# A change to a kernel

A Trainium2 kernel in Tile for eight cores. Each change is traced through the code before it is run; then its result is given, and at the end why.

## The inputs

From the reference program:

~~~python
D_MODEL = 2048
BATCH = 1
SEQ = 256
DEPTH = 1
CHUNK = 64
D_PLE = 256
FOX_HEAD_DIM = 64
FOX_WIDTH = D_MODEL // 2
FOX_HEADS = FOX_WIDTH // FOX_HEAD_DIM
Q_BLOCK = 128
SSD_HEAD_DIM = 64
SSD_WIDTH = D_MODEL // 2
SSD_HEADS = SSD_WIDTH // SSD_HEAD_DIM
SSD_GROUPS = 2
SSD_STATE = 128
SSD_CONV = 4
SSD_CONV_DIM = SSD_WIDTH + 2 * SSD_GROUPS * SSD_STATE
MIX_WIDTH = FOX_WIDTH + SSD_WIDTH
IN_SPLITS = [
    FOX_WIDTH,
    FOX_WIDTH,
    FOX_WIDTH,
    FOX_HEADS,
    SSD_WIDTH,
    SSD_GROUPS * SSD_STATE,
    SSD_GROUPS * SSD_STATE,
    SSD_WIDTH,
    SSD_HEADS,
]
IN_COLS = int(sum(IN_SPLITS))
D_FF = 5632
FFN_CONV = 3
EPS = 1e-6
kernel_name = "hybrid_fox_ssd_convffn_ple"
_drawn_inputs = setup_float32
def setup_float32(seed: int = 0) -> dict:
    key = jax.random.key(0)
    ks = jax.random.split(key, 24)
    f32 = jnp.float32
    def nrm(k, shape, scale):
        return jax.random.normal(k, shape, f32) * scale
    def gain(k, shape):
        return 1.0 + 0.05 * jax.random.normal(k, shape, f32)
    dt0 = jnp.exp(jax.random.uniform(ks[8], (DEPTH, SSD_HEADS), f32,
                                     np.log(1e-3).astype(np.float32), np.log(1e-1).astype(np.float32)))
    dt_bias = dt0 + jnp.log(-jnp.expm1(-dt0))
    return {
        "x": jax.random.normal(ks[0], (BATCH, SEQ, D_MODEL), f32),
        "p": jax.random.normal(ks[1], (DEPTH, BATCH, SEQ, D_PLE), f32),
        "mix_norm_w": gain(ks[2], (DEPTH, D_MODEL)),
        "w_in": nrm(ks[3], (DEPTH, D_MODEL, IN_COLS), D_MODEL ** -0.5),
        "fox_forget_bias": jax.random.uniform(ks[4], (DEPTH, FOX_HEADS), f32, 1.0, 4.0),
        "ssd_conv_w": nrm(ks[5], (DEPTH, SSD_CONV, SSD_CONV_DIM), SSD_CONV ** -0.5),
        "ssd_conv_b": nrm(ks[6], (DEPTH, SSD_CONV_DIM), 0.02),
        "ssd_dt_bias": dt_bias,
        "ssd_A_log": jnp.log(jax.random.uniform(ks[7], (DEPTH, SSD_HEADS), f32, 1.0, 16.0)),
        "ssd_D": gain(ks[9], (DEPTH, SSD_HEADS)),
        "ssd_norm_w": gain(ks[10], (DEPTH, SSD_WIDTH)),
        "w_out": nrm(ks[11], (DEPTH, MIX_WIDTH, D_MODEL), MIX_WIDTH ** -0.5),
        "ffn_norm_w": gain(ks[12], (DEPTH, D_MODEL)),
        "w_gate_up": nrm(ks[13], (DEPTH, D_MODEL, 2 * D_FF), D_MODEL ** -0.5),
        "ffn_conv_w": nrm(ks[14], (DEPTH, FFN_CONV, D_FF), FFN_CONV ** -0.5),
        "ffn_conv_b": nrm(ks[15], (DEPTH, D_FF), 0.02),
        "w_down": nrm(ks[16], (DEPTH, D_FF, D_MODEL), D_FF ** -0.5),
        "ple_norm_w": gain(ks[17], (DEPTH, D_MODEL)),
        "w_ple_gate": nrm(ks[18], (DEPTH, D_MODEL, D_MODEL), D_MODEL ** -0.5),
        "w_ple_proj": nrm(ks[19], (DEPTH, D_PLE, D_MODEL), D_PLE ** -0.5),
        "final_norm_w": gain(ks[20], (D_MODEL,)),
    }
def setup_float32(seed=0):
    import zlib
    import numpy as np
    out = dict(_drawn_inputs(seed))
    spreads = {}
    factors = {'ssd_conv_b': 3.428, 'ffn_conv_b': 6.964, 'ple_norm_w': 8.0}
    for name, (base, spread) in spreads.items():
        noise = np.random.default_rng([zlib.crc32(name.encode()), seed]).standard_normal(out[name].shape)
        drawn = base * np.exp(spread * noise) if base else spread * noise
        out[name] = __import__('jax').numpy.asarray(drawn.astype(out[name].dtype))
    for name, factor in factors.items():
        out[name] = (out[name] * factor).astype(out[name].dtype)
    return out
def setup_inputs():
    return {k: jnp.asarray(v).astype(jnp.bfloat16) for k, v in setup_float32(0).items()}
~~~

## The kernel

This version passes the check below. Parts that the changes do not touch are left out, as marked.

~~~python
from contextlib import ExitStack
from concourse import mybir
import concourse.bass as bass
ALU = mybir.AluOpType
AF = mybir.ActivationFunctionType
AX = mybir.AxisListType
AXES = ("core_a", "core_b", "hbm")
EPS = 1e-6
NEG = -1e30
DEPTH = 4
CS = (0, 128, 384)
def input_shard_spec():
    return {
        "fox_forget_bias": (None, AXES),
        "ssd_dt_bias": (None, AXES),
        "ssd_A_log": (None, AXES),
        "ssd_D": (None, AXES),
        "ssd_norm_w": (None, AXES),
        "w_out": (None, None, AXES),
        "ffn_norm_w": (None, AXES),
        "ffn_conv_w": (None, None, AXES),
        "ffn_conv_b": (None, AXES),
# ... lines 23 to 28 left out
class VF:
    def __init__(self, f):
        self.f = f
        self.b = f[:].bitcast(mybir.dt.bfloat16)
    def __getitem__(self, i):
        return self.b[i]
def kernel(tc, ins, outs):
    nc = tc.nc
    bf = mybir.dt.bfloat16
    f32 = mybir.dt.float32
    out = outs[0]
    V, S, G, T = nc.vector, nc.scalar, nc.gpsimd, nc.tensor
# ... lines 41 to 46 left out
    rot = (pid + 1) & 3
    src = pid // 2
    srcr = (src + 3) & 3
    groups = [list(range(8))]
    with tc.sbuf_pool(name="w", bufs=1) as W, tc.sbuf_pool(name="wk", bufs=2) as K2, \
            tc.sbuf_pool(name="wk1", bufs=1) as K1, \
            tc.psum_pool(name="mm", bufs=5) as PM, tc.psum_pool(name="mx", bufs=3) as PX, ExitStack() as es:
        ee = ExitStack()
        E = ee.enter_context(tc.sbuf_pool(name="early", bufs=1))
        win = ins["w_in"][0].rearrange("(k p) c -> p k c", p=128)
        xv = ins["x"][0].rearrange("(t p) d -> p t d", p=128)
        xt = E.tile([128, 2, 2048], bf, name="xt")
        nc.sync.dma_start(out=xt[:, 0, :], in_=xv[:, 0, :])
        pr = W.tile([18, 128], bf, name="pr")
        S.dma_start(out=pr[0:16, :], in_=ins["mix_norm_w"][0].rearrange("(a b) -> a b", b=128))
        wfd = E.tile([128, 2, 32], bf, name="wfd")
        xo = W.tile([128, 2, 256], bf, name="xo")
        def const(name, dt, base, fill, pattern, cm, op):
            c = W.tile([128, 128], dt, name=name)
            G.memset(c[:], base)
            G.affine_select(out=c[:], in_=c[:], pattern=pattern, compare_op=op, fill=fill, base=0,
                            channel_multiplier=cm)
            return c
        idb = const("idb", bf, 0.0, 1.0, [[-1, 128]], 1, ALU.not_equal)
        mhalf = W.tile([128, 1], f32, name="mhalf")
        G.memset(mhalf[:], -0.5)
        idf = const("idf", f32, 0.0, 1.0, [[-1, 128]], 1, ALU.not_equal)
        wrm = W.tile([128, 512], bf, name="wrm")
        V.memset(wrm[:], 0.0)
        cbz = W.tile([128, 512], bf, name="cbz")
        V.memset(cbz[:], 0.0)
        on_h = W.tile([128, 128], bf, name="on_h")
        V.memset(on_h[:], 0.5)
        hp = W.tile([128, 4, 2], bf, name="hp")
        cvr = E.tile([4, 512], bf, name="cvr")
        pr2 = W.tile([5, 128], bf, name="pr2")
# ... lines 83 to 85 left out
        fcr = E.tile([4, 768], bf, name="fcr")
        cw = ins["ssd_conv_w"][0]
        cb = ins["ssd_conv_b"]
        wi = [E.tile([128, 16, 256], bf, name="wi%d" % i) for i in range(3)]
        offs = (pid * 256 + 3088, pid * 256, rot * 256 + grp * (4624 - 2048) + 2048)
        chain = []
        def wload(out, in_):
            d = nc.sync.dma_start(out=out, in_=in_)
            if len(chain) >= DEPTH:
                tc.add_manual_dep(d.ins, chain[-DEPTH].ins.name,
                                  mybir.DependencyInfo(mybir.DependencyClass.Sync, mybir.DependencyReason.DATA), reason="prefetch depth")
            chain.append(d)
        def wi_load(i, a, b):
            wload(wi[i][:, a:b, :], win[:, a:b, bass.ds(offs[i], 256)])
        wi_load(0, 0, 8)
        nc.sync.dma_start(out=xt[:, 1, :], in_=xv[:, 1, :])
        nc.sync.dma_start(out=xo[:], in_=xv[:, :, bass.ds(pid * 256, 256)])
        nc.sync.dma_start(out=pr[16:18, :], in_=ins["mix_norm_w"][0, bass.ds(pid * 256, 256)].rearrange("(a b) -> a b", b=128))
        wrow = ins["w_in"][0, bass.ds(pid * 256, 256), :].rearrange("(k p) c -> p k c", p=128)
        nc.sync.dma_start(out=wfd[:, :, 0:16], in_=wrow[:, :, 3072:3088])
        nc.sync.dma_start(out=wfd[:, :, 16:32], in_=wrow[:, :, 5648:5664])
        wi_load(0, 8, 16)
        for a, m, o in ((0, 128, pid * 128), (128, 384, grp * 128 + 1024)):
            nc.sync.dma_start(out=cvr[:, a:a + m], in_=cw[:, bass.ds(o, m)])
        wi_load(1, 0, 8)
        for a, m, o in ((0, 128, pid * 128), (128, 384, grp * 128 + 1024)):
            nc.sync.dma_start(out=cbz[0:1, a:a + m], in_=cb[:, bass.ds(o, m)])
        for i, p in enumerate(("fox_forget_bias", "ssd_dt_bias", "ssd_A_log", "ssd_D")):
            nc.sync.dma_start(out=hp[:, i, :], in_=ins[p][0].partition_broadcast(128))
        wi_load(1, 8, 16)
        wi_load(2, 0, 8)
        wi_load(2, 8, 16)
        nc.sync.dma_start(out=fcr[0:3, 0:704], in_=ins["ffn_conv_w"][0])
        nc.sync.dma_start(out=fcr[3:4, 0:704], in_=ins["ffn_conv_b"][0:1, :])
        wo = W.tile([128, 16, 256], bf, name="wo")
# ... lines 121 to 123 left out
        wgu = W.tile([128, 16, 2, 704], bf, name="wgu")
        wguv = ins["w_gate_up"][0].rearrange("(k p) c -> p k c", p=128)
        for a, b in ((0, 384), (384, 704)):
            for g in range(2):
                for c in range(0, 16, 2):
                    wload(wgu[:, c:c + 2, g, a:b], wguv[:, c:c + 2, bass.ds(pid * 704 + (g * 5632 + a), b - a)])
        wd = W.tile([128, 8, 6, 256], bf, name="wd")
        V.memset(wd[64:128, :, 5, :], 0.0)
# ... lines 132 to 136 left out
        pt = W.tile([128, 2, 256], bf, name="pt")
        wload(pt[:], ins["p"][0, 0].rearrange("(t p) d -> p t d", p=128))
        wpp = W.tile([128, 2, 256], bf, name="wpp")
        wload(wpp[:], ins["w_ple_proj"][0].rearrange("(k p) c -> p k c", p=128))
        fnb = W.tile([128, 256], bf, name="fnb")
# ... lines 142 to 146 left out
        oc2 = W.tile([128, 1], bf, name="oc2")
        V.memset(oc2[:], 1.0 / 2048)
        oc4 = W.tile([128, 1], bf, name="oc4")
        V.memset(oc4[:], 4.0 / 2048)
        oc1 = W.tile([128, 1], bf, name="oc1")
        V.memset(oc1[:], 1.0 / 1024)
        uc = E.tile([128, 3, 259], bf, name="uc")
        V.memset(uc[:, :, 0:3], 0.0)
        gs = W.tile([128, 6, 258], bf, name="gs")
        V.memset(gs[:], 0.0)
        es.enter_context(tc.manual_schedule(engines={mybir.EngineType.PE, mybir.EngineType.DVE, mybir.EngineType.Activation,
                                             mybir.EngineType.Pool}))
        def warm(n):
            ps = PM.tile([128, 512], f32, name="pm")
            for i in range(n):
                T.matmul(ps[:], wrm[:, 0:128], wrm[:], start=True, stop=True)
        warm(7)
        prT = W.tile([128, 32], f32, name="prT")
        mixw, mixo, ffw, plw, sdw = prT[:, 0:16], prT[:, 16:18], prT[:, 18:20], prT[:, 20:22], prT[:, 22:23]
        def mix_cols():
            ps = PX.tile([128, 32], bf, name="px")
            T.transpose(ps[:, 0:16], pr[0:16, :], idb[0:16, 0:16])
            V.tensor_copy(prT[:, 0:16], ps[:, 0:16])
        def mixo_cols():
            ps = PX.tile([128, 32], bf, name="px")
            T.transpose(ps[:, 0:18], pr[:], idb[0:18, 0:18])
            V.tensor_copy(mixo, ps[:, 16:18])
        ssq = W.tile([128, 2], f32, name="ssq")
        rsc = W.tile([128, 2], f32, name="rsc")
        hT = E.tile([128, 16, 256], bf, name="hT")
        rsb = W.tile([128, 2, 128], f32, name="rsb")
        junk = E.tile([128, 2048], bf, name="junk")
        def xprep(t):
            tsl = slice(t * 128, t * 128 + 128)
            for g in range(4):
                ps = PM.tile([128, 4, 128], bf, name="pm")
                for k in range(4):
                    kk = 4 * g + k
                    T.transpose(ps[:, k, :], xt[:, t, kk * 128:(kk + 1) * 128], idb[:])
                V.tensor_tensor(out=hT[:, 4 * g:4 * g + 4, tsl], in0=ps[:],
                                in1=mixw[:, 4 * g:4 * g + 4].unsqueeze(2).to_broadcast([128, 4, 128]), op=ALU.mult)
            S.activation(junk[:], xt[:, t, :], AF.Square, accum_out=ssq[:, t:t + 1])
            V.tensor_scalar(ssq[:, t:t + 1], ssq[:, t:t + 1], 1.0 / 2048, EPS, ALU.mult, ALU.add)
            G.tensor_tensor(out=rsc[:, t:t + 1], in0=ssq[:, t:t + 1], in1=mhalf[:], op=ALU.pow)
        def xstat(t):
            ps = PX.tile([128, 128], f32, name="px")
            T.matmul(ps[:], rsc[:, t:t + 1].to_broadcast([128, 128]), idf[:], start=True, stop=True)
            S.copy(rsb[:, t, :], ps[:])
        def rs(t, n):
            return rsb[:, t, :].unsqueeze(1).to_broadcast([128, n, 128])
        z4 = W.tile([128, 2, 4], f32, name="z4")
        cat = W.tile([128, 2, 6], f32, name="cat")
        chl = W.tile([128, 2, 2, 6], bf, name="chl")
        sp, dA = cat[:, :, 0:4], cat[:, :, 4:6]
        e4 = W.tile([128, 2, 4], f32, name="e4")
        Ah = W.tile([128, 2], f32, name="Ah")
        hb = hp[:, 0:2, :].rearrange("p a b -> p (a b)")
        xoT = W.tile([128, 2, 256], bf, name="xoT")
        wfs = E.tile([128, 2, 32], bf, name="wfs")
        sF = E.tile([128, 8, 2, 4], f32, name="sF")
        rxF = E.tile([128, 8, 8], f32, name="rxF")
        z8 = W.tile([128, 2, 4], f32, name="z8")
        def alltoall(dst, src, stream):
            with tc.collective(replica_groups=groups, shared_outs=[dst], sems=1, stream=stream) as cc:
                (recv,) = cc.sems
                inc = cc.remote_dma_broadcast_einops(dst, src, remote_sem=recv, rearrange="R P S F -> S P R F")
                cc.wait_inc(recv, inc, acquire=[dst])
        def gates_mm():
            mixo_cols()
            ps = PX.tile([128, 2, 256], bf, name="px")
            for j in range(2):
                for t in range(2):
                    T.transpose(ps[:, j, t * 128:t * 128 + 128], xo[:, t, j * 128:j * 128 + 128], idb[:])
            S.copy(xoT[:], ps[:])
            V.tensor_tensor(out=wfs[:], in0=wfd[:], in1=mixo.unsqueeze(2).to_broadcast([128, 2, 32]), op=ALU.mult)
            pf = PX.tile([128, 2, 32], f32, name="px")
            for t in range(2):
                for j in range(2):
                    T.matmul(pf[:, t, :], xoT[:, j, t * 128:t * 128 + 128], wfs[:, j, :], start=(j == 0), stop=(j == 1))
            for c in (0, 2):
                V.tensor_copy(sF[:, :, :, c:c + 2].rearrange("p d t c -> p t d c"),
                              pf[:, :, 8 * c:8 * c + 16].rearrange("p t (d c) -> p t d c", c=2))
            alltoall(rxF[:], sF[:].rearrange("p d t c -> p d (t c)"), "f")
        def gates_a():
            V.tensor_reduce(z8[:].rearrange("p t c -> p (t c)"), rxF[:].rearrange("p r f -> p f r"), AX.X, ALU.add)
            for t in range(2):
                V.scalar_tensor_tensor(z4[:, t, :], z8[:, t, :], rsc[:, t:t + 1], hb, ALU.mult, ALU.add)
            V.tensor_scalar(z4[:, :, 0:2], z4[:, :, 0:2], -1.0, None, ALU.mult)
            V.scalar_tensor_tensor(e4[:], z4[:], -1.0, z4[:], ALU.mult, ALU.max)
            S.activation(e4[:], e4[:], AF.Exp, scale=-1.0)
            S.activation(Ah[:], hp[:, 2, :], AF.Exp)
            S.activation(e4[:], e4[:], AF.Ln, bias=1.0)
        def gates_b():
            V.scalar_tensor_tensor(sp, z4[:], 0.0, e4[:], ALU.max, ALU.add)
            for t in range(2):
                V.scalar_tensor_tensor(dA[:, t, :], sp[:, t, 2:4], -1.0, Ah[:], ALU.mult, ALU.mult)
            V.tensor_copy(chl[:, 0, :, :], cat[:])
            V.tensor_tensor(out=chl[:, 1, :, :], in0=cat[:], in1=chl[:, 0, :, :], op=ALU.subtract)
        def cum(dst, t, c, m, start, stop):
            for i in range(2):
                T.matmul(dst, chl[:, i, t, c:c + 1].to_broadcast([128, 128]), m[:], start=start and i == 0,
                         stop=stop and i == 1)
        cvc = W.tile([128, 3, 4], f32, name="cvc")
        cdg = E.tile([128, 3, 4, 128], bf, name="cdg")
        dcl = W.tile([128, 1], f32, name="dcl")
        ddg = E.tile([128, 128], bf, name="ddg")
        def ssd_params():
            ps = PX.tile([128, 32], bf, name="px")
            T.transpose(ps[:, 0:5], pr2[:], idb[0:5, 0:5])
            V.tensor_copy(prT[:, 18:23], ps[:, 0:5])
            ps = PX.tile([128, 3, 4], bf, name="px")
            for i in range(3):
                T.transpose(ps[:, i, :], cvr[:, CS[i]:CS[i] + 128], idb[0:4, 0:4])
            V.tensor_scalar(cvc[:], ps[:], 0.5, None, ALU.mult)
            for i in range(3):
                for k in range(4):
                    if k < 2:
                        S.activation(cdg[:, i, k, :], idb[:], AF.Copy, scale=cvc[:, i, k:k + 1])
                    else:
                        V.tensor_scalar(cdg[:, i, k, :], idb[:], cvc[:, i, k:k + 1], None, ALU.mult)
        def skip_diag():
            V.tensor_copy(dcl[0:64, :], hp[0:64, 3, 0:1])
            V.tensor_copy(dcl[64:128, :], hp[64:128, 3, 1:2])
            V.tensor_scalar(ddg[:], idb[:], dcl[:], None, ALU.mult)
        qT = E.tile([128, 2, 256], bf, name="qT")
        V.memset(qT[:], 0.0)
        kT = E.tile([128, 256], bf, name="kT")
        vn = E.tile([128, 2, 192], bf, name="vn")
        V.memset(vn[:, :, 64:128], 0.0)
        zT = E.tile([128, 256], bf, name="zT")
        vT = E.tile([128, 256], bf, name="vT")
        def ends(ap):
            return ap.rearrange("p (a b) -> p a b", a=3)[:, 0:3:2, :]
        sA = xt[:].rearrange("p t d -> p (t d)")[:, 0:3584].rearrange("p (s f) -> p s f", s=14)
        sB = junk[:].rearrange("p (s f) -> p s f", s=8)
        rxA = E.tile([128, 8, 256], bf, name="rxA")
        rxB = E.tile([128, 8, 256], bf, name="rxB")
        def rs2(n):
            return rsb[:].rearrange("p t f -> p (t f)").unsqueeze(1).to_broadcast([128, n, 256])
        pA = []
        def proj_a(t, ks):
            if not pA:
                pA.extend(PM.tile([128, 256], f32, name="pm") for e in range(2))
            for k in range(*ks):
                for e in range(2):
                    T.matmul(pA[e][:, t * 128:t * 128 + 128], wi[0][:, k, e * 128:e * 128 + 128],
                             hT[:, k, t * 128:t * 128 + 128], start=(k == 0), stop=(k == 15))
        def send_a():
            xc = E.tile([128, 2, 256], bf, name="xc")
            for e, o in ((0, slot_a), (1, slot_a1)):
                V.tensor_tensor(out=xc[:, e:e + 1, :], in0=pA[e][:].unsqueeze(1), in1=rs2(1), op=ALU.mult)
                V.tensor_copy(sA[:, bass.ds(o, 4), :], xc[:, e:e + 1, :].to_broadcast([128, 4, 256]))
            alltoall(rxA[:], sA[:, 0:8, :], "xa")
        def recv_a():
            V.tensor_copy(uc[:, 0:1, 3:259], rxA[:, bass.ds(src, 1), :])
            V.tensor_copy(uc[:, 1:3, 3:259], rxA[:, 4:6, :])
        def proj_b(i, hooks={}):
            n = 0
            for e in range(2):
                ps = PM.tile([128, 256], f32, name="pm")
                for k in range(16):
                    T.matmul(ps[:], wi[i][:, k, e * 128:e * 128 + 128], hT[:, k, :], start=(k == 0), stop=(k == 15))
                    n += 1
                    if n in hooks:
                        hooks[n]()
                V.tensor_tensor(out=sB[:, bass.ds((slot_b if i == 1 else rot * 2) + e, 1), :],
                                in0=ps[:].unsqueeze(1), in1=rs2(1), op=ALU.mult)
        def recv_b():
            for h in range(2):
                hs = slice(64 * h, 64 * h + 64)
                V.tensor_scalar(qT[hs, h:h + 1, :], rxB[hs, bass.ds(src, 1), :], 0.125, None, ALU.mult)
            V.tensor_copy(kT[:].unsqueeze(1), rxB[:, bass.ds(src + 4, 1), :])
            S.copy(zT[:].unsqueeze(1), rxB[:, bass.ds(srcr + 4, 1), :])
            S.copy(vT[:].unsqueeze(1), rxB[:, bass.ds(srcr, 1), :])
        def v_tok():
            ps = PX.tile([128, 2, 128], bf, name="px")
            for t in range(2):
                T.transpose(ps[:, t, :], vT[:, t * 128:t * 128 + 128], idb[:])
            for t in range(2):
                V.tensor_copy(ends(vn[:, t, :]), ps[:, t, :].rearrange("p (a b) -> p a b", a=2))
        xbc = E.tile([128, 3, 256], bf, name="xbc")
        xn = E.tile([128, 2, 192], bf, name="xn")
        V.memset(xn[:, :, 64:128], 0.0)
        pay = [VF(W.tile([128, 129], f32, name="pay%d" % t)) for t in range(2)]
        yev = [VF(W.tile([128, 8, 129], f32, name="yev%d" % t)) for t in range(2)]
        def bcol(ap):
            return ap.to_broadcast([128, 128])
        pes = {}
        def fox_s(t):
            nk = t + 1
            sc = PX.tile([128, 2, 256], f32, name="px")
            for h in range(2):
                T.matmul(sc[:, h, 0:128 * nk], qT[:, h, t * 128:t * 128 + 128], kT[:, 0:128 * nk], start=True, stop=False)
                cum(sc[:, h, t * 128:t * 128 + 128], t, h, tri, False, False)
                if t == 1:
                    cum(sc[:, h, 0:128], 0, h, nsg, False, False)
                T.matmul(sc[:, h, t * 128:t * 128 + 128], idb[:], mkq[:], start=False, stop=True)
            pes[t] = sc
        def fox_e(t):
            nk, sc = t + 1, pes[t]
            nm = K2.tile([128, 2], f32, name="nm")
            V.tensor_reduce(nm[:], sc[:, :, 0:128 * nk], AX.X, ALU.max, negate=True)
            pe = K2.tile([128, 2, 256], bf, name="pe")
            sm = K2.tile([128, 2], f32, name="sm")
            for h in range(2):
                S.activation(pe[:, h, 0:128 * nk], sc[:, h, 0:128 * nk], AF.Exp, bias=nm[:, h:h + 1],
                             accum_out=sm[:, h:h + 1])
            V.reciprocal(sm[:], sm[:])
            for h in range(2):
                V.tensor_scalar(pe[:, h, 0:128 * nk], pe[:, h, 0:128 * nk], sm[:, h:h + 1], None, ALU.mult)
            pes[t] = pe
        def fox_t(t):
            nk, pe = t + 1, pes[t]
            pT = PX.tile([128, 2, 2, 128], bf, name="px")
            for h in range(2):
                for b in range(nk):
                    T.transpose(pT[:, h, b, :], pe[:, h, b * 128:(b + 1) * 128], idb[:])
            pes[t] = pT
        def fox_v(t):
            nk, pT = t + 1, pes[t]
            pTs = K1.tile([128, 2, 2, 128], bf, name="pTs")
            V.tensor_copy(pTs[:, :, 0:nk, :], pT[:, :, 0:nk, :])
            yp = PX.tile([128, 128], f32, name="px")
            for h in range(2):
                for b in range(nk):
                    T.matmul(yp[:], vn[:, b, 64 * h:64 * h + 128], pTs[:, h, b, :], start=(h == 0 and b == 0),
                             stop=(h == 1 and b == nk - 1))
            S.copy(pay[t][:, 0:128], yp[:])
        def conv(t):
            tsl = slice(t * 128, t * 128 + 128)
            cv = PX.tile([128, 3, 128], f32, name="px")
            for i in range(3):
                for k in range(4):
                    T.matmul(cv[:, i, :], cdg[:, i, k, :], uc[:, i, t * 128 + k:t * 128 + k + 128], start=(k == 0), stop=False)
                T.matmul(cv[:, i, :], cbz[:, CS[i]:CS[i] + 128], on_h[:], start=False, stop=True)
            th = K2.tile([128, 3, 128], f32, name="th")
            S.activation(th[:], cv[:], AF.Tanh)
            V.scalar_tensor_tensor(xbc[:, :, tsl], th[:], 1.0, cv[:], ALU.add, ALU.mult)
        sst = ({}, {})
        def decay(t):
            ab = PX.tile([128, 4, 128], f32, name="px")
            for h in range(2):
                cum(ab[:, h, :], t, 4 + h, tri, True, False)
                T.matmul(ab[:, h, :], idb[:], mkl[:], start=False, stop=True)
                if t == 1:
                    cum(ab[:, 2 + h, :], t, 4 + h, tri, True, True)
            cl = PX.tile([128, 2, 2], f32, name="px")
            for i in range(2):
                T.matmul(cl[:, 0, :], tri[:], chl[:, i, t, 4:6], start=(i == 0), stop=(i == 1))
            if t == 1:
                for i in range(2):
                    T.matmul(cl[:, 1, :], nsg[:], chl[:, i, 0, 4:6], start=(i == 0), stop=(i == 1))
            na = K2.tile([128, 2, 2], f32, name="na")
            V.tensor_scalar(na[:, 0:t + 1, :], cl[:, 0:t + 1, :], -1.0, None, ALU.mult)
            de = K1.tile([128, 4, 128], f32, name="de")
            for h in range(2):
                S.activation(de[:, h, :], ab[:, h, :], AF.Exp, bias=na[:, 0, h:h + 1])
                if t == 1:
                    S.activation(de[:, 2 + h, :], ab[:, 2 + h, :], AF.Exp, bias=na[:, 1, h:h + 1])
            sst[t]['de'] = de
        def zgate(t):
            tsl = slice(t * 128, t * 128 + 128)
            tz = K2.tile([128, 128], f32, name="tz")
            S.activation(tz[:], zT[:, tsl], AF.Tanh, scale=0.5)
            V.scalar_tensor_tensor(tz[:], tz[:], 1.0, zT[:, tsl], ALU.add, ALU.mult)
            sst[t]['tz'] = tz
        def ssd_a(t):
            tsl = slice(t * 128, t * 128 + 128)
            de = sst[t]['de']
            gp = PX.tile([128, 2, 128], f32, name="px")
            T.matmul(gp[:, 0, :], xbc[:, 1, tsl], xbc[:, 2, tsl], start=True, stop=True)
            if t == 1:
                T.matmul(gp[:, 1, :], xbc[:, 1, 0:128], xbc[:, 2, tsl], start=True, stop=True)
            xp = PX.tile([128, 128], bf, name="px")
            T.transpose(xp[:], xbc[:, 0, tsl], idb[:])
            V.tensor_copy(ends(xn[:, t, :]), xp[:].rearrange("p (a b) -> p a b", a=2))
            wm = E.tile([128, 2 + 2 * t, 128], bf, name="wm%d" % t)
            for h in range(2):
                V.scalar_tensor_tensor(wm[:, h, :], de[:, h, :], sp[:, t, 2 + h:3 + h], gp[:, 0, :], ALU.mult, ALU.mult)
                if t == 1:
                    V.scalar_tensor_tensor(wm[:, 2 + h, :], de[:, 2 + h, :], sp[:, 0, 2 + h:3 + h], gp[:, 1, :],
                                           ALU.mult, ALU.mult)
            sst[t]['wm'] = wm
        def ssd_b(t):
            tsl = slice(t * 128, t * 128 + 128)
            tz, wm = sst[t]['tz'], sst[t]['wm']
            yp = PX.tile([128, 128], f32, name="px")
            T.matmul(yp[:], ddg[:], xbc[:, 0, tsl], start=True, stop=False)
            for h in range(2):
                hs = slice(64 * h, 64 * h + 128)
                if t == 1:
                    T.matmul(yp[:], xn[:, 0, hs], wm[:, 2 + h, :], start=False, stop=False)
                T.matmul(yp[:], xn[:, t, hs], wm[:, h, :], start=False, stop=(h == 1))
            yg = K2.tile([128, 128], f32, name="yg")
            V.scalar_tensor_tensor(yg[:], yp[:], 0.5, tz[:], ALU.mult, ALU.mult)
            sq = K2.tile([128, 128], bf, name="sqy")
            S.activation(sq[:], yg[:], AF.Square)
            V.tensor_scalar(pay[t][:, 128:256], yg[:], sdw, None, ALU.mult)
            sst[t]['sq'] = sq
        def ssd_c(t):
            ss = PX.tile([128, 1], f32, name="px")
            T.matmul(ss[:], sst[t]['sq'][:], oc1[:], start=True, stop=True)
            V.tensor_scalar(pay[t].f[:, 128:129], ss[:], EPS / 8, None, ALU.add)
        def gather(dst, src, t):
            with tc.collective(replica_groups=groups, shared_outs=[dst.f[:]], sems=1, stream="s%d" % t) as cc:
                (recv,) = cc.sems
                inc = cc.remote_dma_broadcast_einops(dst.f[:], src.f[:], remote_sem=recv, repeat="R p f -> S p R f")
                cc.wait_inc(recv, inc, acquire=[dst.f[:]])
        def fold(out, v):
            a = K2.tile([128, 4], f32, name="fa")
            G.tensor_tensor(out=a[:], in0=v[:, 0:4], in1=v[:, 4:8], op=ALU.add)
            b = K2.tile([128, 2], f32, name="fb")
            G.tensor_tensor(out=b[:], in0=a[:, 0:2], in1=a[:, 2:4], op=ALU.add)
            G.tensor_tensor(out=out, in0=b[:, 0:1], in1=b[:, 1:2], op=ALU.add)
        def rstd_col(ev, late=False):
            st = K2.tile([128, 1], f32, name="st")
            (V.tensor_reduce if late else fold)(st[:], ev.f[:, :, 128:129].rearrange("p r o -> p (r o)"),
                                                *((AX.X, ALU.add) if late else ()))
            G.tensor_tensor(out=st[:], in0=st[:], in1=mhalf[:], op=ALU.pow)
            return st
        def rstd_bc(st, name):
            ps = PX.tile([128, 128], f32, name="px")
            T.matmul(ps[:], bcol(st[:]), idf[:], start=True, stop=True)
            r = K2.tile([128, 128], f32, name=name)
            S.copy(r[:], ps[:])
            return r
        x1 = W.tile([128, 2, 256], f32, name="x1")
        hp1 = [VF(W.tile([128, 129], f32, name="hp1%d" % t)) for t in range(2)]
        def pay_a(dst, sq, x, w, j):
            V.tensor_scalar(dst, x, w[:, j:j + 1], None, ALU.mult)
            S.activation(sq, x, AF.Square)
        def pay_b(dst, sqs, col, scale=1.0):
            ss = PX.tile([128, 1], f32, name="px")
            for i, q in enumerate(sqs):
                T.matmul(ss[:], q, col, start=(i == 0), stop=(i == len(sqs) - 1))
            V.tensor_scalar(dst, ss[:], scale * EPS / 8, None, ALU.add)
        def out_proj(t, st):
            tsl = slice(t * 128, t * 128 + 128)
            sq = K2.tile([128, 2, 128], bf, name="sqx")
            for j in range(2):
                ps = PM.tile([128, 2, 128], f32, name="pm")
                js = slice(128 * j, 128 * j + 128)
                for k in range(8):
                    T.matmul(ps[:, 1, :], wo[:, 8 + k, js], yev[t][:, k, 128:256], start=(k == 0), stop=(k == 7))
                for k in range(8):
                    T.matmul(ps[:, 0, :], wo[:, k, js], yev[t][:, k, 0:128], start=(k == 0), stop=False)
                T.matmul(ps[:, 0, :], idb[:], xoT[:, j, tsl], start=False, stop=True)
                if j == 0:
                    r = rstd_bc(st, "rs1")
                tm = K2.tile([128, 128], f32, name="tm")
                V.tensor_tensor(out=tm[:], in0=ps[:, 1, :], in1=r[:], op=ALU.mult)
                V.tensor_tensor(out=x1[:, j, tsl], in0=ps[:, 0, :], in1=tm[:], op=ALU.add)
                pay_a(hp1[t][:, 128 * j:128 * j + 128], sq[:, j, :], x1[:, j, tsl], ffw, j)
            return lambda: pay_b(hp1[t].f[:, 128:129], [sq[:, 0, :], sq[:, 1, :]], oc2[:])
        fcc = W.tile([128, 6, 4], f32, name="fcc")
        def ffn_params():
            ps = PX.tile([128, 6, 4], bf, name="px")
            for i in range(6):
                n = 128 if i < 5 else 64
                T.transpose(ps[0:n, i, :], fcr[:, i * 128:i * 128 + n], idb[0:4, 0:4])
            V.tensor_scalar(fcc[:, 0:5, :], ps[:, 0:5, :], 0.5, None, ALU.mult)
            V.tensor_scalar(fcc[0:64, 5, :], ps[0:64, 5, :], 0.5, None, ALU.mult)
        def tail_weights():
            for g in range(2):
                V.tensor_copy(wtl[:, :, 64 * g:64 * g + 64], wgu[:, :, g, 640:704])
        def gate_up(t, g, hooks={}):
            def h(k):
                return hev[t][:, k // 2, (k % 2) * 128:(k % 2) * 128 + 128]
            gsl = slice(2 + t * 128, 130 + t * 128)
            tl = (3 * g, 3 * g + 1, 3 * g + 2)
            nu = 3 - g
            ps = PM.tile([128, 4, 128], f32, name="pm")
            for i, m in enumerate(tl):
                for k in range(16):
                    w = wgu[:, k, 0, m * 128:m * 128 + 128] if m < 5 else wtl[:, k, :]
                    T.matmul(ps[:, i, :], w, h(k), start=(k == 0), stop=(k == 15))
                if i in hooks:
                    hooks[i]()
            if g == 0:
                self_r[t] = rstd_bc(self_r[t], "rs2")
            r = self_r[t]
            def rb(n):
                return r[:].unsqueeze(1).to_broadcast([128, n, 128])
            up = K2.tile([128, 3, 128], bf, name="up")
            V.tensor_tensor(out=gs[:, tl[0]:tl[0] + nu, gsl], in0=ps[:, 0:nu, :], in1=rb(nu), op=ALU.mult)
            if g == 1:
                V.tensor_tensor(out=gs[0:64, 5, gsl], in0=ps[0:64, 2, :], in1=r[0:64, :], op=ALU.mult)
                V.tensor_tensor(out=up[0:64, 2, :], in0=ps[64:128, 2, :], in1=r[64:128, :], op=ALU.mult)
            pu = PM.tile([128, 4, 128], f32, name="pm")
            for i in range(nu):
                m = tl[i]
                for k in range(16):
                    T.matmul(pu[:, i, :], wgu[:, k, 1, m * 128:m * 128 + 128], h(k), start=(k == 0), stop=(k == 15))
            cv = K2.tile([128, 3, 128], f32, name="cvf")
            for i, m in enumerate(tl):
                n = 128 if m < 5 else 64
                o = t * 128
                S.activation(cv[0:n, i, :], gs[0:n, m, o + 2:o + 130], AF.Identity, bias=fcc[0:n, m, 3:4],
                             scale=fcc[0:n, m, 2:3])
                for k in (1, 0):
                    V.scalar_tensor_tensor(cv[0:n, i, :], gs[0:n, m, o + k:o + k + 128], fcc[0:n, m, k:k + 1],
                                           cv[0:n, i, :], ALU.mult, ALU.add)
            th = K2.tile([128, 3, 128], f32, name="thf")
            sl = K2.tile([128, 3, 128], bf, name="s1")
            for p, a, b in ([(128, 0, 3)] if g == 0 else [(128, 0, 2), (64, 2, 3)]):
                S.activation(th[0:p, a:b, :], cv[0:p, a:b, :], AF.Tanh)
                V.scalar_tensor_tensor(sl[0:p, a:b, :], th[0:p, a:b, :], 1.0, cv[0:p, a:b, :], ALU.add, ALU.mult)
            V.tensor_tensor(out=up[:, 0:nu, :], in0=pu[:, 0:nu, :], in1=rb(nu), op=ALU.mult)
            for p, a, b in ([(128, 0, 3)] if g == 0 else [(128, 0, 2), (64, 2, 3)]):
                V.tensor_tensor(out=act[t][0:p, g, a:b, :], in0=up[0:p, a:b, :], in1=sl[0:p, a:b, :], op=ALU.mult)
        self_r = {}
        def gather_act(t, g):
            with tc.collective(replica_groups=groups, shared_outs=[aev[t][g][:]], sems=1, stream="a%d" % g) as cc:
                (recv,) = cc.sems
                inc = cc.remote_dma_broadcast_einops(aev[t][g][:], act[t][:, g, :, :].rearrange("p i f -> p (i f)"),
                                                     remote_sem=recv, repeat="R p f -> S p R f")
                cc.wait_inc(recv, inc, acquire=[aev[t][g][:]])
        hp2 = VF(W.tile([128, 129], f32, name="hp2"))
        hpj = [VF(W.tile([128, 64 + j], f32, name="hpj%d" % j)) for j in range(2)]
        def down(t, j, hooks={}):
            tsl = slice(t * 128, t * 128 + 128)
            ps = PM.tile([128, 128], f32, name="pm")
# ... lines 569 to 578 left out
        def x2_tok(t):
            ps = PX.tile([128, 256], f32, name="px")
            for j in range(2):
                T.transpose(ps[:, j * 128:j * 128 + 128], x2[t][:, j, :], idf[:])
            S.copy(x2n[t][:], ps[:])
        pT = W.tile([128, 2, 256], bf, name="pT2")
        def ple_proj_a():
            ps = PX.tile([128, 2, 256], bf, name="px")
            for j in range(2):
                for t in range(2):
                    T.transpose(ps[:, j, t * 128:t * 128 + 128], pt[:, t, j * 128:j * 128 + 128], idb[:])
            V.tensor_copy(pT[:], ps[:])
        def ple_proj_b():
            for t in range(2):
                ps = PX.tile([128, 256], f32, name="px")
                for j in range(2):
                    T.matmul(ps[:], pT[:, j, t * 128:t * 128 + 128], wpp[:, j, :], start=(j == 0), stop=(j == 1))
                V.tensor_scalar(pjh[:, t, :], ps[:], 0.5, None, ALU.mult)
        pay4 = [VF(W.tile([128, 129], f32, name="pay4%d" % t)) for t in range(2)]
        def ple(t, hooks={}):
            ss = K2.tile([128, 2], f32, name="ss4")
            st = K2.tile([128, 1], f32, name="stp")
            sv = pev0.f[:, :, 128:129] if t == 0 else pevj[1].f[:, :, 64:65]
            V.tensor_reduce(st[:], sv.rearrange("p r o -> p (r o)"), AX.X, ALU.add)
            G.tensor_tensor(out=st[:], in0=st[:], in1=mhalf[:], op=ALU.pow)
            pc = [PM.tile([128, 128], f32, name="pm") for c in range(2)]
# ... lines 605 to 614 left out
            th = K1.tile([128, 256], f32, name="thp")
            x3 = K1.tile([128, 256], f32, name="x3")
            sq = K2.tile([128, 256], bf, name="sq4")
            cs = [slice(0, 128), slice(128, 256)]
            for c in range(2):
                S.activation(th[:, cs[c]], pc[c][:], AF.Tanh, scale=st[:])
            for c in range(2):
                V.scalar_tensor_tensor(th[:, cs[c]], th[:, cs[c]], 1.0, pjh[:, t, cs[c]], ALU.add, ALU.mult)
                V.tensor_tensor(out=x3[:, cs[c]], in0=th[:, cs[c]], in1=x2n[t][:, cs[c]], op=ALU.add)
                S.activation(sq[:, cs[c]], x3[:, cs[c]], AF.Square, accum_out=ss[:, c:c + 1])
            V.tensor_scalar(ss[:, 0:1], ss[:, 0:1], 1.0 / 2048, EPS / 8, ALU.mult, ALU.add)
            V.tensor_tensor(out=pay4[t][:, 0:256], in0=x3[:], in1=fnb[:], op=ALU.mult)
            V.tensor_scalar(pay4[t].f[:, 128:129], ss[:, 1:2], 1.0 / 2048, ss[:, 0:1], ALU.mult, ALU.add)
        def final(t):
            st = rstd_col(oev[t], late=True)
            ov = out[0].rearrange("(t p) (r d) -> p t r d", p=128, r=8)
            V.tensor_scalar(oev[t][:, 0:4, 0:256], oev[t][:, 0:4, 0:256], st[:], None, ALU.mult)
            S.activation(oev[t][:, 4:6, 0:256], oev[t][:, 4:6, 0:256], AF.Copy, scale=st[:])
            V.tensor_scalar(oev[t][:, 6:8, 0:256], oev[t][:, 6:8, 0:256], st[:], None, ALU.mult)
            nc.sync.dma_start(out=ov[:, t, 0:4, :], in_=oev[t][:, 0:4, 0:256])
            nc.sync.dma_start(out=ov[:, t, 4:8, :], in_=oev[t][:, 4:8, 0:256])
        hev = [VF(W.tile([128, 8, 129], f32, name="hev0"))]
        mix_cols()
        xprep(0)
        warm(3)
        proj_a(0, (0, 8))
        xprep(1)
        xstat(0)
        proj_a(0, (8, 16))
        gates_mm()
        proj_a(1, (0, 16))
        xstat(1)
        send_a()
        ssd_params()
        proj_b(1, {20: lambda: (gates_a(), skip_diag())})
        proj_b(2, {8: gates_b, 16: lambda: decay(0)})
        alltoall(rxB[:], sB, "xb")
        recv_a()
        conv(0)
        decay(1)
        ssd_a(0)
        conv(1)
        warm(4)
        recv_b()
        fox_s(0)
        fox_e(0)
        v_tok()
        zgate(0)
        ssd_b(0)
        fox_s(1)
        ssd_c(0)
        fox_t(0)
        fox_v(0)
        gather(yev[0], pay[0], 0)
        fox_e(1)
        ssd_a(1)
        zgate(1)
        fox_t(1)
        ssd_b(1)
        fox_v(1)
        ssd_c(1)
        ffn_params()
        gather(yev[1], pay[1], 1)
        warm(8)
        out_proj(0, rstd_col(yev[0]))()
        gather(hev[0], hp1[0], 0)
        out_proj(1, rstd_col(yev[1]))()
        self_r[0] = rstd_col(hev[0])
        ee.close()
        L = es.enter_context(tc.sbuf_pool(name="late", bufs=1, reuse_waits="tile"))
        hev.append(VF(L.tile([128, 8, 129], f32, name="hev1")))
        act = [L.tile([128, 2, 3, 128], bf, name="act%d" % t) for t in range(2)]
        for t in range(2):
            G.memset(act[t][64:128, 1, 2, :], 0.0)
        aev = [[L.tile([128, 8, 384], bf, name="aev%d%d" % (t, g)) for g in range(2)] for t in range(2)]
        x2 = [L.tile([128, 2, 128], f32, name="x2%d" % t) for t in range(2)]
        sq2 = L.tile([128, 2, 2, 128], bf, name="sq2")
        x2n = [L.tile([128, 256], f32, name="x2n%d" % t) for t in range(2)]
        pev0 = yev[0]
        pevj = [VF(L.tile([128, 8, 64 + j], f32, name="pevj%d" % j)) for j in range(2)]
        oev = hev
        pjh = L.tile([128, 2, 256], f32, name="pjh")
        wtl = L.tile([128, 16, 128], bf, name="wtl")
        wpg = L.tile([128, 16, 256], bf, name="wpg")
        wpgv = ins["w_ple_gate"][0].rearrange("(k p) c -> p k c", p=128)
        for h in range(8):
            wload(wpg[:, 2 * h:2 * h + 2, :], wpgv[:, 2 * h:2 * h + 2, :])
        gather(hev[1], hp1[1], 1)
        gate_up(0, 0)
        gather_act(0, 0)
        tail_weights()
        gate_up(0, 1)
        self_r[1] = rstd_col(hev[1])
        gather_act(0, 1)
        gate_up(1, 0)
# ... lines 710 to 717 left out
        pay_a(hp2[:, 128:256], sq2[:, 0, 1, :], x2[0][:, 1, :], plw, 1)
        down(1, 0, {16: lambda: pay_b(hp2.f[:, 128:129], [sq2[:, 0, 0, :], sq2[:, 0, 1, :]], oc4[:], 4.0),
                    32: lambda: x2_tok(0)})
        gather(pev0, hp2, 0)
        pay_a(hpj[0][:, 0:128], sq2[:, 1, 0, :], x2[1][:, 0, :], plw, 0)
        gather(pevj[0], hpj[0], 1)
        down(1, 1)
        pay_a(hpj[1][:, 0:128], sq2[:, 1, 1, :], x2[1][:, 1, :], plw, 1)
        ple(0, {8: lambda: pay_b(hpj[1].f[:, 64:65], [sq2[:, 1, 0, :], sq2[:, 1, 1, :]], oc4[:], 4.0)})
        gather(pevj[1], hpj[1], 2)
        x2_tok(1)
# ... lines 729 to 734 left out
~~~

## The check

Each version is built for the chip and then run in the instruction-level simulator with its race detector on. The run must end, and the outputs must be finite and agree with the reference within bounds. A version can fail by a data race, a semaphore race, a deadlock, NaN or inf, wrong values, a read of memory that it has not written, or a refusal by the build. The simulator fills memory that was never written with NaN and refuses most reads of bytes that still belong to an earlier tile. Tile gives a tile its slot at its first write; tiles of one tag take their slots in the order in which the code first writes them, while other ready work may be reordered; a deadlock over slots is found when the kernel is built.

## Change 1, to the kernel above

~~~diff
--- before.py
+++ after.py
@@ -50,7 +50,7 @@
     groups = [list(range(8))]
     with tc.sbuf_pool(name="w", bufs=1) as W, tc.sbuf_pool(name="wk", bufs=2) as K2, \
             tc.sbuf_pool(name="wk1", bufs=1) as K1, \
-            tc.psum_pool(name="mm", bufs=5) as PM, tc.psum_pool(name="mx", bufs=3) as PX, ExitStack() as es:
+            tc.psum_pool(name="mm", bufs=4) as PM, tc.psum_pool(name="mx", bufs=4) as PX, ExitStack() as es:
         ee = ExitStack()
         E = ee.enter_context(tc.sbuf_pool(name="early", bufs=1))
         win = ins["w_in"][0].rearrange("(k p) c -> p k c", p=128)
@@ -99,12 +99,12 @@
             wload(wi[i][:, a:b, :], win[:, a:b, bass.ds(offs[i], 256)])
         wi_load(0, 0, 8)
         nc.sync.dma_start(out=xt[:, 1, :], in_=xv[:, 1, :])
+        wi_load(0, 8, 16)
         nc.sync.dma_start(out=xo[:], in_=xv[:, :, bass.ds(pid * 256, 256)])
         nc.sync.dma_start(out=pr[16:18, :], in_=ins["mix_norm_w"][0, bass.ds(pid * 256, 256)].rearrange("(a b) -> a b", b=128))
         wrow = ins["w_in"][0, bass.ds(pid * 256, 256), :].rearrange("(k p) c -> p k c", p=128)
         nc.sync.dma_start(out=wfd[:, :, 0:16], in_=wrow[:, :, 3072:3088])
         nc.sync.dma_start(out=wfd[:, :, 16:32], in_=wrow[:, :, 5648:5664])
-        wi_load(0, 8, 16)
         for a, m, o in ((0, 128, pid * 128), (128, 384, grp * 128 + 1024)):
             nc.sync.dma_start(out=cvr[:, a:a + m], in_=cw[:, bass.ds(o, m)])
         wi_load(1, 0, 8)
@@ -211,7 +211,7 @@
                 (recv,) = cc.sems
                 inc = cc.remote_dma_broadcast_einops(dst, src, remote_sem=recv, rearrange="R P S F -> S P R F")
                 cc.wait_inc(recv, inc, acquire=[dst])
-        def gates_mm():
+        def gates_t():
             mixo_cols()
             ps = PX.tile([128, 2, 256], bf, name="px")
             for j in range(2):
@@ -219,6 +219,7 @@
                     T.transpose(ps[:, j, t * 128:t * 128 + 128], xo[:, t, j * 128:j * 128 + 128], idb[:])
             S.copy(xoT[:], ps[:])
             V.tensor_tensor(out=wfs[:], in0=wfd[:], in1=mixo.unsqueeze(2).to_broadcast([128, 2, 32]), op=ALU.mult)
+        def gates_mm():
             pf = PX.tile([128, 2, 32], f32, name="px")
             for t in range(2):
                 for j in range(2):
@@ -270,11 +271,8 @@
             V.tensor_scalar(ddg[:], idb[:], dcl[:], None, ALU.mult)
         qT = E.tile([128, 2, 256], bf, name="qT")
         V.memset(qT[:], 0.0)
-        kT = E.tile([128, 256], bf, name="kT")
         vn = E.tile([128, 2, 192], bf, name="vn")
         V.memset(vn[:, :, 64:128], 0.0)
-        zT = E.tile([128, 256], bf, name="zT")
-        vT = E.tile([128, 256], bf, name="vT")
         def ends(ap):
             return ap.rearrange("p (a b) -> p a b", a=3)[:, 0:3:2, :]
         sA = xt[:].rearrange("p t d -> p (t d)")[:, 0:3584].rearrange("p (s f) -> p s f", s=14)
@@ -315,15 +313,11 @@
             for h in range(2):
                 hs = slice(64 * h, 64 * h + 64)
                 V.tensor_scalar(qT[hs, h:h + 1, :], rxB[hs, bass.ds(src, 1), :], 0.125, None, ALU.mult)
-            V.tensor_copy(kT[:].unsqueeze(1), rxB[:, bass.ds(src + 4, 1), :])
-            S.copy(zT[:].unsqueeze(1), rxB[:, bass.ds(srcr + 4, 1), :])
-            S.copy(vT[:].unsqueeze(1), rxB[:, bass.ds(srcr, 1), :])
         def v_tok():
             ps = PX.tile([128, 2, 128], bf, name="px")
             for t in range(2):
-                T.transpose(ps[:, t, :], vT[:, t * 128:t * 128 + 128], idb[:])
-            for t in range(2):
-                V.tensor_copy(ends(vn[:, t, :]), ps[:, t, :].rearrange("p (a b) -> p a b", a=2))
+                T.transpose(ps[:, t:t + 1, :], rxB[:, bass.ds(srcr, 1), t * 128:t * 128 + 128], idb[:])
+            return lambda: [V.tensor_copy(ends(vn[:, t, :]), ps[:, t, :].rearrange("p (a b) -> p a b", a=2)) for t in range(2)]
         xbc = E.tile([128, 3, 256], bf, name="xbc")
         xn = E.tile([128, 2, 192], bf, name="xn")
         V.memset(xn[:, :, 64:128], 0.0)
@@ -336,7 +330,7 @@
             nk = t + 1
             sc = PX.tile([128, 2, 256], f32, name="px")
             for h in range(2):
-                T.matmul(sc[:, h, 0:128 * nk], qT[:, h, t * 128:t * 128 + 128], kT[:, 0:128 * nk], start=True, stop=False)
+                T.matmul(sc[:, h:h + 1, 0:128 * nk], qT[:, h, t * 128:t * 128 + 128], rxB[:, bass.ds(src + 4, 1), 0:128 * nk], start=True, stop=False)
                 cum(sc[:, h, t * 128:t * 128 + 128], t, h, tri, False, False)
                 if t == 1:
                     cum(sc[:, h, 0:128], 0, h, nsg, False, False)
@@ -351,6 +345,9 @@
             for h in range(2):
                 S.activation(pe[:, h, 0:128 * nk], sc[:, h, 0:128 * nk], AF.Exp, bias=nm[:, h:h + 1],
                              accum_out=sm[:, h:h + 1])
+            pes[t] = (pe, sm)
+        def fox_n(t):
+            nk, (pe, sm) = t + 1, pes[t]
             V.reciprocal(sm[:], sm[:])
             for h in range(2):
                 V.tensor_scalar(pe[:, h, 0:128 * nk], pe[:, h, 0:128 * nk], sm[:, h:h + 1], None, ALU.mult)
@@ -404,15 +401,14 @@
                 if t == 1:
                     S.activation(de[:, 2 + h, :], ab[:, 2 + h, :], AF.Exp, bias=na[:, 1, h:h + 1])
             sst[t]['de'] = de
-        def zgate(t):
+        tz = E.tile([128, 256], f32, name="tz")
+        def zgate_a():
+            S.activation(tz[:].unsqueeze(1), rxB[:, bass.ds(srcr + 4, 1), :], AF.Tanh, scale=0.5)
+        def zgate_b(t):
             tsl = slice(t * 128, t * 128 + 128)
-            tz = K2.tile([128, 128], f32, name="tz")
-            S.activation(tz[:], zT[:, tsl], AF.Tanh, scale=0.5)
-            V.scalar_tensor_tensor(tz[:], tz[:], 1.0, zT[:, tsl], ALU.add, ALU.mult)
-            sst[t]['tz'] = tz
+            V.scalar_tensor_tensor(tz[:, tsl].unsqueeze(1), tz[:, tsl].unsqueeze(1), 1.0, rxB[:, bass.ds(srcr + 4, 1), tsl], ALU.add, ALU.mult)
         def ssd_a(t):
             tsl = slice(t * 128, t * 128 + 128)
-            de = sst[t]['de']
             gp = PX.tile([128, 2, 128], f32, name="px")
             T.matmul(gp[:, 0, :], xbc[:, 1, tsl], xbc[:, 2, tsl], start=True, stop=True)
             if t == 1:
@@ -420,6 +416,9 @@
             xp = PX.tile([128, 128], bf, name="px")
             T.transpose(xp[:], xbc[:, 0, tsl], idb[:])
             V.tensor_copy(ends(xn[:, t, :]), xp[:].rearrange("p (a b) -> p a b", a=2))
+            sst[t]['gp'] = gp
+        def ssd_w(t):
+            de, gp = sst[t]['de'], sst[t]['gp']
             wm = E.tile([128, 2 + 2 * t, 128], bf, name="wm%d" % t)
             for h in range(2):
                 V.scalar_tensor_tensor(wm[:, h, :], de[:, h, :], sp[:, t, 2 + h:3 + h], gp[:, 0, :], ALU.mult, ALU.mult)
@@ -429,7 +428,7 @@
             sst[t]['wm'] = wm
         def ssd_b(t):
             tsl = slice(t * 128, t * 128 + 128)
-            tz, wm = sst[t]['tz'], sst[t]['wm']
+            wm = sst[t]['wm']
             yp = PX.tile([128, 128], f32, name="px")
             T.matmul(yp[:], ddg[:], xbc[:, 0, tsl], start=True, stop=False)
             for h in range(2):
@@ -437,8 +436,11 @@
                 if t == 1:
                     T.matmul(yp[:], xn[:, 0, hs], wm[:, 2 + h, :], start=False, stop=False)
                 T.matmul(yp[:], xn[:, t, hs], wm[:, h, :], start=False, stop=(h == 1))
+            sst[t]['yp'] = yp
+        def ssd_y(t):
+            yp = sst[t]['yp']
             yg = K2.tile([128, 128], f32, name="yg")
-            V.scalar_tensor_tensor(yg[:], yp[:], 0.5, tz[:], ALU.mult, ALU.mult)
+            V.scalar_tensor_tensor(yg[:], yp[:], 0.5, tz[:, t * 128:t * 128 + 128], ALU.mult, ALU.mult)
             sq = K2.tile([128, 128], bf, name="sqy")
             S.activation(sq[:], yg[:], AF.Square)
             V.tensor_scalar(pay[t][:, 128:256], yg[:], sdw, None, ALU.mult)
@@ -641,45 +643,55 @@
         xprep(1)
         xstat(0)
         proj_a(0, (8, 16))
+        gates_t()
+        proj_a(1, (0, 8))
+        xstat(1)
+        proj_a(1, (8, 16))
         gates_mm()
-        proj_a(1, (0, 16))
-        xstat(1)
         send_a()
         ssd_params()
-        proj_b(1, {20: lambda: (gates_a(), skip_diag())})
-        proj_b(2, {8: gates_b, 16: lambda: decay(0)})
+        proj_b(1, {24: gates_a})
+        proj_b(2, {8: lambda: (skip_diag(), recv_a()), 20: gates_b, 28: lambda: decay(0)})
         alltoall(rxB[:], sB, "xb")
-        recv_a()
         conv(0)
         decay(1)
+        conv(1)
         ssd_a(0)
-        conv(1)
-        warm(4)
+        ssd_w(0)
+        ssd_a(1)
+        warm(2)
+        ssd_b(0)
         recv_b()
         fox_s(0)
+        zgate_a()
+        vc = v_tok()
         fox_e(0)
-        v_tok()
-        zgate(0)
-        ssd_b(0)
+        zgate_b(0)
+        ssd_y(0)
+        vc()
+        fox_n(0)
         fox_s(1)
+        fox_t(0)
         ssd_c(0)
-        fox_t(0)
         fox_v(0)
         gather(yev[0], pay[0], 0)
         fox_e(1)
-        ssd_a(1)
-        zgate(1)
+        ssd_w(1)
+        ssd_b(1)
+        zgate_b(1)
+        ssd_y(1)
+        fox_n(1)
         fox_t(1)
-        ssd_b(1)
+        ssd_c(1)
         fox_v(1)
-        ssd_c(1)
         ffn_params()
+        warm(2)
+        st0 = rstd_col(yev[0])
         gather(yev[1], pay[1], 1)
-        warm(8)
-        out_proj(0, rstd_col(yev[0]))()
+        fin0 = out_proj(0, st0)
+        fin0()
         gather(hev[0], hp1[0], 0)
         out_proj(1, rstd_col(yev[1]))()
-        self_r[0] = rstd_col(hev[0])
         ee.close()
         L = es.enter_context(tc.sbuf_pool(name="late", bufs=1, reuse_waits="tile"))
         hev.append(VF(L.tile([128, 8, 129], f32, name="hev1")))
@@ -700,6 +712,7 @@
         for h in range(8):
             wload(wpg[:, 2 * h:2 * h + 2, :], wpgv[:, 2 * h:2 * h + 2, :])
         gather(hev[1], hp1[1], 1)
+        self_r[0] = rstd_col(hev[0])
         gate_up(0, 0)
         gather_act(0, 0)
         tail_weights()
~~~

### Trace

1. The diff in order:
- Pools: `mm` goes from 5 to 4 slots and `mx` from 3 to 4; 8 PSUM banks in total, as before.
- Loads: `wi_load(0, 8, 16)` moves before the `xo`, `pr[16:18]` and `wfd` loads.
- `gates_mm` splits into `gates_t` (two `px`, `xoT`, `wfs`) and `gates_mm` (`pf`, `sF`, `rxF`).
- `kT`, `zT`, `vT` and their copies go; PE, ACT and DVE read `rxB` with `bass.ds`. `v_tok` returns its copies as a closure.
- `fox_e` splits off `fox_n`; `pes[t]` holds `(pe, sm)` between them.
- `zgate` becomes `zgate_a` (whole `tz`, now an `E` tile) and `zgate_b(t)`.
- `ssd_a` splits off `ssd_w` (reads `de`, `gp`; writes `wm`); `ssd_b` splits off `ssd_y`.
- Call order: `recv_a` and `skip_diag` move into hooks of `proj_b(2)`, `conv(1)` before `ssd_a(0)`, `ssd_a(1)` early, `ssd_w(1)` late.
- `st0` is computed before `gather(yev[1], ...)`; `self_r[0]` after `gather(hev[1], ...)`.

2. PSUM pool `mm` at 4. Before `send_a`, `pA` holds 2 `pm` slots, leaving 2 for the four `pm` tiles of `xprep(1)`, each freed by its DVE multiply. `proj_b` holds one tile at a time after `pA` is consumed. `gate_up` holds `ps` and `pu`, 2 tiles. `ple` takes two `pc`; its middle lines are left out. The printed lines never need more than 4.

3. Loads. `wi_load(0, 8, 16)` remains second in `chain`, so the prefetch distances are the same. `xo` and `wfd` are still written before `gates_t` reads them. `gates_t` writes `xoT` and `wfs`; `gates_mm` reads both later. Clean.

4. `pA` accumulation. `proj_a(0, (8, 16))` ends with `stop=(k == 15)` before `proj_a(1, (0, 8))` issues `start=True` at k=0 in the same bank. The Trainium skill's PSUM page says such a start clears bits over the whole bank while leaving the data. The t=0 group is complete, so its sums remain.

5. `px` slots around the new long-lived `gp1`. Can five be live at once? In call order: `gp1` is live from `ssd_a(1)`; `xp1` goes at its copy; then `yp0` (2 live), `sc0` (3), `v_tok`'s `ps` (4). `fox_e(0)` frees `sc0`, `ssd_y(0)` frees `yp0`, `vc()` frees `ps`. Then `sc1` (2), `pT0` (3), `ss` (4), freed in `ssd_c(0)`; then `fox_v(0)`'s `yp` after `pT0` is copied. At most 4.
Would rotation rather than a free pool trap `gp1`? In the passing version `pA` sits across the four `pm` tiles of `xprep(1)` with 5 slots: rotation would give 0 to the first warm tile, 1–4 to `xprep(0)`, 0 to `warm(3)`, 1–2 to `pA`, then 3, 4, 0, 1, hitting `pA[0]` before its second half. That version passes, so slots are taken from whichever are free.

6. The other single-slot tiles in the reordered region. `de = K1.tile([128, 4, 128], f32, name="de")` is untouched, and `K1` has `bufs=1`. `decay(0)` and `decay(1)` therefore share one slot under one tag. The first write of `de1` must wait until the last reader of `de0` has finished. That reader is now the DVE instruction in `ssd_w(0)`: `V.scalar_tensor_tensor(wm[:, h, :], de[:, h, :], ...)`.

7. Is that wait met? `tc.manual_schedule` lists PE, DVE, Activation and Pool, so these keep code order. After `proj_b(2)` the calls are `conv(0)`, `decay(1)`, `conv(1)`, `ssd_a(0)`, `ssd_w(0)`.
ACT order:
- `conv(0)`: Tanh.
- `decay(1)`: `S.activation(de[:, h, :], ab[:, h, :], AF.Exp, ...)`, first write of `de1`.
- `conv(1)`: `S.activation(th[:], cv[:], AF.Tanh)`.

DVE order:
- `conv(0)`: multiply into `xbc[:, :, 0:128]`.
- `decay(1)`: `na`.
- `conv(1)`: `V.scalar_tensor_tensor(xbc[:, :, tsl], th[:], 1.0, cv[:], ...)`.
- `ssd_a(0)`: copy of `xp` into `xn`.
- `ssd_w(0)`: two multiplies that read `de0`.

Edges: ACT's `de1` Exp waits for DVE's `ssd_w(0)`, by the slot. DVE's `ssd_w(0)` stands behind DVE's `conv(1)` multiply. That multiply reads `th`, written by ACT's `conv(1)` Tanh. The Tanh stands behind ACT's `de1` Exp. The cycle closes. The skill's ScalarE and VectorE queues are strict FIFO, so nothing at run time passes the blocked instruction.

8. Did the earlier order contain the cycle? There the calls were `conv(0)`, `decay(1)`, `ssd_a(0)`, `conv(1)`, and `ssd_a(0)` held the `de0` readers. ACT waited at the `de1` Exp; DVE did `na`, then `ssd_a(0)`, needing only PE's `gp`, `xp` and `conv(0)`'s `xbc`. The DVE `conv(1)` multiply came after the readers. With three `px` slots, `ab1`, `gp0` and `xp0` fitted while ACT waited. So no cycle existed; moving `conv(1)` between `decay(1)` and the readers of `de0` creates it.

9. Could another slot break the cycle? `th` is in `K2` with two slots: `th1` needs no wait, yet ACT cannot reach it. A second `de` slot would, but `tc.sbuf_pool(name="wk1", bufs=1) as K1` stands unchanged, and no other tile is written under that name. The extra `mx` slot is PSUM and irrelevant to `de`.

10. Remaining places. `recv_a` on DVE inside `proj_b(2)` waits for "xa", which each core sends in `send_a` earlier; it depends on no later work. `uc` has its first three columns zeroed beforehand. `tz` is written whole by `zgate_a` before `zgate_b(0)`, and `zgate_b(1)` precedes `ssd_y(1)`. `pes[0]` goes `sc`, `(pe, sm)`, `pe`, `pT` in the order used. `self_r[0]` is set before `gate_up(0, 0)` reads it, and `st0` before `out_proj(0, st0)`.

11. PE reads of `rxB[:, bass.ds(srcr, 1), ...]`. Do shapes agree? `sc[:, h:h + 1, 0:128 * nk]` matches a `[128, 1, n]` moving operand, and the transpose output keeps the unit dimension too. Whether PE holds the registers of `pid` depends on left-out lines 41 to 46; the Trainium skill does not say. This stays an open risk of a refusal and carries no finding.

12. Weighing. The `de` cycle is certain on every schedule, since ACT and DVE are both held to code order and the single slot is printed. It concerns slots, so the build should find it. The register operands on PE are only a possibility. The forecast is a deadlock over the slot of `de`, between `decay(1)` on ACT and `conv(1)` followed by `ssd_w(0)` on DVE.

Verdict before the run: it deadlocks (chance of passing: 4 in 100).

### Result

The version deadlocked.

~~~text
concourse.bass_interp.DeadlockException: Deadlock detected!
Tile de_654 (needed by I-655, InstActivation from kernel.py::400) is waiting for a slot of tag 'de' (without tag= or offset=, a tile's tag is its name) of pool 'wk1' (bufs=1); all of that tag's slots are held by de_604.
If the tiles on a line above must be live at the same time, raise bufs= for their tag or give some of them another tag.
Core 0, ins I-656, InstActivation from kernel.py::402 deadlocked waiting for instruction I-655, InstActivation from kernel.py::400 to start in instruction I-656
Core 0, ins I-657, InstActivation from kernel.py::400 deadlocked waiting for instruction I-656, InstActivation from kernel.py::402 to start in instruction I-657
Core 0, ins I-657, InstActivation from kernel.py::400 deadlocked waiting for instruction I-655, InstActivation from kernel.py::400 to start in instruction I-657
Core 0, ins I-658, InstActivation from kernel.py::402 deadlocked waiting for instruction I-656, InstActivation from kernel.py::402 to start in instruction I-658
Core 0, ins I-658, InstActivation from kernel.py::402 deadlocked waiting for instruction I-655, InstActivation from kernel.py::400 to start in instruction I-658
Core 0, ins I-676, InstActivation from kernel.py::380 deadlocked waiting for instruction I-658, InstActivation from kernel.py::402 to start in instruction I-676
Core 0, ins I-677, InstTensorScalarPtr from kernel.py::381 deadlocked waiting for instruction I-676, InstActivation from kernel.py::380 to complete in instruction I-677
Core 0, ins I-682, InstTensorCopy from kernel.py::418 deadlocked waiting for instruction I-677, InstTensorScalarPtr from kernel.py::381 to start in instruction I-682
Core 0, ins I-684, InstTensorScalarPtr from kernel.py::424 deadlocked waiting for instru
~~~

## Trying a fix

Step 7 found it: I-655, the Exp at line 400, is the first write of `de_654` and waits for the `wk1` slot held by `de_604`; I-676, I-677 and I-684 are further members of its cycle that the message names before it is cut. Calling `conv(1)` before `decay(1)` breaks it without another slot.

~~~diff
--- before.py
+++ after.py
@@ -655,6 +655,6 @@
         alltoall(rxB[:], sB, "xb")
         conv(0)
+        conv(1)
         decay(1)
-        conv(1)
         ssd_a(0)
         ssd_w(0)
~~~

The Tanh and multiply of `conv(1)` now precede the waiting Exp, so DVE reaches `ssd_w(0)` and frees `de`. While ACT waits, `ab` keeps one of four `px` slots; `gp` and `xp` of t=0 fit beside it, and `cl` is freed by DVE. SBUF does not grow. The remaining risk is a second fault hidden by the deadlock, such as the direct `rxB` operands on PE; it weighs moderately. Chance of passing: 85 in 100.

The patched version passed the check.

The run confirms that calling `conv(1)` before `decay(1)` cures the deadlock; the patched version was not run on a chip. The message does not print the whole cycle: it is cut inside the line of I-684, before it says what that instruction waits for. That I-684, a read of `de_604` in `ssd_w(0)`, stands behind I-682 on DVE and must run before the slot is free comes from the code. It keeps the rest of change 1, `conv(1)` before `ssd_a(0)` included. It gives up the place of `decay(1)` ahead of `conv(1)`, so the second Exp now stands behind the second Tanh. A slot of its own for each `de` is another possible repair.

## Why change 1 failed

The deciding rule comes from the code and the message: under one tag with `bufs=1`, the second tile's first write waits for the first tile's last use, and `tc.manual_schedule` lets neither DVE nor Activation pass a blocked instruction. Before the change, `ssd_a(0)` held the first `de`'s readers and came ahead of `conv(1)`, so DVE reached them without the second Tanh.

On a chip. The build stops while the instructions are being ordered, so no program exists and nothing reaches a chip.

The trace in hindsight. The forecast of the trace was right. Steps 6 and 7 decided it and hold, and the message names the tag and pool that they name. Step 8's account of the earlier order also recounts: `ab`, `gp` and `xp` fill three `px` slots, since `cl` is released by the `na` write.

Step 11 left open whether PE may read `rxB` at register offsets, a doubt that rested on left-out lines. The patched version keeps those reads and passes, so the build and simulator accept them.

Its pools stay at 4 and 4, so the pass also shows that these slot counts suffice in its order, the left-out lines of `ple` that step 2 set aside included.

To carry over. When calls are reordered under a fixed engine order, find each tag that gets more tiles than it has slots, and check that nothing which must run before the last use of the tile that holds the slot waits on work queued behind the first write of the tile that takes the slot next.
